# A change to a kernel

A Trainium2 kernel in raw Bass. Each change is traced through the code before it is run; then its result is given, and at the end why.

## The inputs

From the reference program:

~~~python
D_MODEL = 2048
BATCH = 1
SEQ = 256
DEPTH = 2
NORM_EPS = 1e-6
BLOCK = 128
LRU_WIDTH = 1024
LRU_BLOCKS = 8
LRU_BLOCK_DIM = LRU_WIDTH // LRU_BLOCKS
CONV_WIDTH = 4
LRU_C = 8.0
SWA_Q_HEADS = 16
SWA_KV_HEADS = 2
SWA_HEAD_DIM = 64
SWA_GROUP = SWA_Q_HEADS // SWA_KV_HEADS
SWA_WIDTH = SWA_Q_HEADS * SWA_HEAD_DIM
SWA_KV_WIDTH = SWA_KV_HEADS * SWA_HEAD_DIM
WINDOW = 128
EVEN_SPLITS = [LRU_WIDTH, LRU_WIDTH, SWA_WIDTH, SWA_KV_WIDTH, SWA_KV_WIDTH, SWA_WIDTH]
EVEN_IN = sum(EVEN_SPLITS)
EVEN_MIX = LRU_WIDTH + SWA_WIDTH
MLA_HEADS = 8
MLA_Q_RANK = 768
MLA_KV_RANK = 512
MLA_NOPE = 128
MLA_ROPE = 64
MLA_V = 128
MLA_WIDTH = MLA_HEADS * MLA_V
ROPE_THETA = 10000.0
DIFF_HEADS = 8
DIFF_QK = 64
DIFF_V = 2 * DIFF_QK
DIFF_QK_WIDTH = DIFF_HEADS * 2 * DIFF_QK
DIFF_WIDTH = DIFF_HEADS * DIFF_V
DIFF_LAYER_IDX = 1
DIFF_LAMBDA_INIT = 0.8 - 0.6 * math.exp(-0.3 * DIFF_LAYER_IDX)
ODD_IN = sum(ODD_SPLITS)
ODD_MIX = MLA_WIDTH + DIFF_WIDTH
GRID_W = 64
CTX_LEN = 256
def setup_inputs(seed=0):
    out = dict(first_inputs(seed))
    for name, value in second_inputs(seed + 1).items():
        if name != "x":
            out[name + "_2"] = value
    return out
def setup_inputs(seed=0):
    import zlib
    import numpy as np
    out = dict(_drawn_inputs(seed))
    spreads = {}
    factors = {'l0_gate_x_b': 8.0,
     'l0_gate_a_b': 8.0,
     'l0_sinks': 6.919,
     'l1_q_norm': 8.0,
     'l1_kv_norm': 8.0,
     'l1_lambda_q2': 4.414,
     'l1_lambda_k2': 3.03,
     'l1_subln': 4.736,
     'norm_w_2': 4.799,
     'final_norm_w_2': 2.816}
    for name, (base, spread) in spreads.items():
        noise = np.random.default_rng([zlib.crc32(name.encode()), seed]).standard_normal(out[name].shape)
        drawn = base * np.exp(spread * noise) if base else spread * noise
        out[name] = __import__('jax').numpy.asarray(drawn.astype(out[name].dtype))
    for name, factor in factors.items():
        out[name] = (out[name] * factor).astype(out[name].dtype)
    return out
~~~

## The kernel

This version passes the check below. Parts that the changes do not touch are left out, as marked.

~~~python
from contextlib import ExitStack
import numpy as np
import concourse.bass as bass
from concourse import mybir
F32 = mybir.dt.float32
F32R = mybir.dt.float32r
ALU = mybir.AluOpType
ACT = mybir.ActivationFunctionType
AX = mybir.AxisListType.X
ds = bass.ds
P = 128
T = 256
TT = T // P
D = 2048
KT = D // P
EPS = 1e-6
N_PARAM, N_MISC = (7, 7), 7
RING = 4
SLOT = 1152
LRU_W = 1024
SWA_Q, SWA_KV, SWA_D = 1024, 128, 64
C_K = 2 * LRU_W + SWA_Q
C_V = C_K + SWA_KV
C_G = C_V + SWA_KV
Q_RANK, KV_RANK, ROPE_D = 768, 512, 64
CQ_T, CKV_T = Q_RANK // P, KV_RANK // P
C_MG = Q_RANK + KV_RANK + ROPE_D
C_DIFF = C_MG + 1024
MLA_SCALE = float(192) ** -0.5
LAMBDA_INIT = 0.8 - 0.6 * float(np.exp(-0.3))
RET_H = 8
K_SCALE = float(128) ** -0.5
NEG = -1.0e30
STAGES = [("lru", 4, 8), ("kv", 1, 8), ("swa", 4, 8), ("out0", 4, 8),
          ("cq", 3, 8), ("diff", 4, 16), ("mla", 4, 8), ("out1", 4, 8),
          ("ret", 8, 16), ("four", 8, 8), ("out2", 4, 16), ("conv", 16, 16), ("out3", 4, 16)]
DMAS = {"lru": 2, "kv": 5, "swa": 2, "out0": 1, "cq": 1, "diff": 1, "mla": 1, "out1": 1,
        "ret": 2, "four": 2, "out2": 1, "conv": 1, "out3": 1}
COUNT = {s: n for s, n, _ in STAGES}
PIECES = {s: p for s, _, p in STAGES}
BANKS = {"diff": (0, 1, 2, 3), "mla": (2, 4, 0, 1, 3), "ret": (0, 2, 1, 3, 4), "conv": (0, 1, 2, 3)}
BANKS = {s: BANKS.get(s, (0, 1)) for s, _, _ in STAGES}
PAIRS = {"lru": ((0, 1), (2, 3)), "swa": ((2, 3), (0, 1)), "cq": ((0, 1), (2, 3)), "four": ((2, 3), (0, 1)),
         "out0": ((2, 3), (0, 1)), "out1": ((2, 3), (0, 1)), "out2": ((2, 3), (0, 1)), "out3": ((0, 1), (2, 3))}
FULLS = {s: 0 if s == "mla" else len(b) - 1 for s, b in BANKS.items()}
PIECE0, BANK0, FULL0, LAND0 = {}, {}, {}, {}
_g = _b = _f = _l = 0
for _s, _n, _p in STAGES:
    PIECE0[_s], BANK0[_s], FULL0[_s], LAND0[_s] = _g, _b, _f, _l
    _g, _b, _f = _g + _n * _p, _b + _n * len(BANKS[_s]), _f + _n * FULLS[_s]
    _l += _n * _p // RING * 16 * DMAS[_s]
ADA_RING, ADA_N, ADA_K = 4, 512, D // P
_units = [("swa", i, (0, 1, 5, 6)) for i in range(4)] + [("out0", i, range(8)) for i in (1, 2, 3)]
_units += [("cq", i, range(8)) for i in (1, 2)] + [("diff", i, (0, 1, 2, 3, 4, 9, 10, 11, 12, 13)) for i in range(4)]
_units += [("mla", i, (4, 5, 5, 6, 6, 7)) for i in (1, 2, 3)]
_units += [("out1", 0, (1, 3, 3, 4, 4, 5)), ("out1", 1, range(8))]
ADA_AT, ADA_SUM = {}, {}
_where = [(s, i, p) for s, i, ps in _units for p in ps]
for _n, _at in enumerate(_where):
    ADA_AT[_at] = ADA_AT.get(_at, ()) + (_n,)
_first = [(s, i) for s in ("swa", "out0", "cq", "diff", "mla", "out1") for i in range(COUNT[s])]
for _n in range(8):
# ... lines 63 to 69 stand in the diff
LOOPS["conv"] = [(0, 1), (1, 2), (2, 5), (5, 6), (6, 9), (9, 16)]
G_L0, G_L1, G_MOD, CONV_W, CONV_B, GX_B, GA_B, LAM = (
    (0, 0), (0, 16), (0, 32), (0, 64), (0, 96), (0, 104), (0, 112), (0, 120))
ADA_B, G_Q, G_KV, G_SUB, C_X = (1, 0), (1, 96), (1, 102), (1, 106), (1, 107)
CONV3_W, C_CTX = (2, 0), (2, 96)
def constants():
    f = np.float32
    ident = np.eye(P, dtype=f)
    i = np.arange(P)[:, None]
    j = np.arange(P)[None, :]
    causal = np.where(j <= i, 0.0, NEG).astype(f)
    before = np.where(j > i, 0.0, NEG).astype(f)
    zero = np.zeros((P, P), f)
    band = np.concatenate([causal, before, causal], 1)
    full = np.concatenate([causal, zero, causal], 1)
    pos = np.arange(T, dtype=f)
    def rotation(half):
        m = np.zeros((P, P), f)
        for d in range(half):
            m[half + d, d] = -1.0
            m[d, half + d] = 1.0
        return m
    def tables(ang):
        c, s = np.cos(ang).astype(f), np.sin(ang).astype(f)
        return np.concatenate([c, c], 0), np.concatenate([s, s], 0)
    freq = (f(10000.0) ** (-np.arange(32, dtype=f) / f(32))).astype(f)
    cos64, sin64 = tables((pos[None, :] * freq[:, None]).astype(f))
    rot = rotation(32)
    rot[64:, 64:] = rot[:64, :64]
    first = np.concatenate([ident, band, full, np.concatenate([cos64, cos64], 0),
                            np.concatenate([sin64, sin64], 0), rot], 1)
    inv = (f(10000.0) ** (-np.arange(32, dtype=f) / f(32))).astype(f)
    row = (np.arange(T) // 64).astype(f)
    col = (np.arange(T) % 64).astype(f)
    cos128, sin128 = tables(np.concatenate([row[None] * inv[:, None], col[None] * inv[:, None]], 0).astype(f))
    k = np.arange(T)
    ang = 2 * np.pi * ((k[:, None] * k[None, :]) % T) / T
    dc, dsn = (np.cos(ang) / 16).astype(f), (np.sin(ang) / 16).astype(f)
    cs = np.concatenate([dc, dsn], 1).reshape(2, P, 2 * T).transpose(1, 0, 2).reshape(P, -1)
    even, odd = dc[P:].copy(), -dsn[P:]
    even[0] *= 0.5
    odd[0] = dc[0]
    ns = np.concatenate([even, odd], 1)
    rel = (k[None, :] - k[:, None]).astype(f).reshape(2, P, T).transpose(1, 0, 2).reshape(P, -1)
    up = np.broadcast_to(pos + 1, (P, T))
    down = np.broadcast_to(T - pos, (P, T))
    left = np.concatenate([(T - 1 - k).reshape(2, P).T, k.reshape(2, P).T], 1).astype(f)
    second = np.concatenate([cs, ns, np.maximum(rel, 0), np.maximum(-rel, 0), cos128, sin128,
                             rotation(64), up, down, left], 1)
    return np.ascontiguousarray(first, dtype=f), np.ascontiguousarray(second, dtype=f)
def build(nc, d, out, stop_after=None):
    ctx = ExitStack()
    with ctx:
        phase = [ctx]
        def sb(name, shape, dt=F32):
            return phase[0].enter_context(nc.sbuf_tensor(name, shape, dt))
        sems = {}
        def sem(name):
            sems[name] = ctx.enter_context(nc.semaphore(name))
            return sems[name]
# ... lines 130 to 132 left out
        x = sb("x_res", [P, TT, D])
# ... lines 134 to 155 left out
        ada_ring = sb("ada_ring", [P, ADA_RING, ADA_N])
        acc_x = sb("acc_x", [P, 2, ADA_N])
        acc_c = sb("acc_c", [P, 2, ADA_N])
# ... lines 159 to 170 left out
        acc_x2 = sb("acc_x2", [P, ADA_N])
# ... lines 172 to 194 left out
        ada_ring2 = y[:, 16 * T:24 * T].rearrange("p (r n) -> p r n", r=ADA_RING)
        ada_ring3 = const_b[:, 1536:3584].rearrange("p (r n) -> p r n", r=ADA_RING)
# ... lines 197 to 220 left out
        s_au = sem("ada_piece_used")
        s_aps = sem("ada_cols_in_psum")
        s_acol = sem("ada_cols_read")
# ... lines 224 to 226 left out
        s_ctx = sem("ctx_landed")
        s_gain = sem("gain_landed")
        s_inv = sem("last_root_ready")
        s_first = sem("first_tokens_scaled")
        s_second = sem("last_tokens_scaled")
        s_out = sem("out_stored")
        s_set = sem("cleared")
        s_pps = sem("params_in_psum")
        s_pc = sem("params_ready")
        s_pe_ = sem("setup_exp")
        s_dec = sem("decay_logs")
        s_stw = sem("state_weights")
        s_n = {k: sem(f"norm_{k}") for k in ("sum", "mean", "root", "diag", "rows", "rows_sb", "psum", "tile", "hi", "lo")}
        s_added = sem("residual_added")
        s_fin = sem("tokens_scaled")
        s_yh = sem("mix_hi")
        s_yl = sem("mix_lo")
        s_gbias = sem("gate_bias_landed")
        S = {}
        for stage, names in {
            "lru": ("conv", "gates", "gate", "tanh", "sig", "y"),
            "swa": ("gate", "scores", "max", "exp", "prob", "probT", "probT_sb", "o", "y"),
            "cq": ("squares", "sums", "mean", "root", "gained", "hi", "lo"),
            "diff": ("gate", "scores", "max", "exp", "prob", "probT", "probT_sb", "o", "sq", "sum", "mean", "root", "y"),
            "mla": ("gate", "rot", "rope", "scores", "max", "exp", "prob", "probT", "probT_sb", "o", "y"),
            "ret": ("gate", "arg", "tables", "rot", "rope", "state", "state_sb", "scaled", "scores", "decayed",
                    "o", "sq", "mean", "root", "tok", "tokT", "y"),
            "four": ("gate", "folded", "cols", "cols_sb", "rows", "rows_sb", "o", "y"),
            "conv": ("prod", "turned", "y"),
        }.items():
            S[stage] = {k: sem(f"{stage}_{k}") for k in names}
        block = ctx.enter_context(nc.Block())
        order = [s for s, _, _ in STAGES]
        last = order if stop_after is None else order[:order.index(stop_after) + 1]
        def wanted(stage):
            return stage in last
        def stage_loop(eng, stage, unit, post, before):
            for first, end in LOOPS.get(stage, [(0, 1), (1, COUNT[stage])]):
                if end == first:
                    continue
                if end == first + 1:
                    unit(first, (lambda p: post(p, first - 1)) if first else before, first)
                else:
                    with eng.Fori(first, end) as i:
                        unit(i, lambda p: post(p, i - 1), first)
        def nothing(p):
            pass
        def squeezed(post, i):
            def hook(p):
                post(2 * p, i)
                post(2 * p + 1, i)
            return hook
        def placed(steps):
            def hook(p):
                for step in steps.get(p, ()):
                    step()
            return hook
        NORM_BANKS = {0: 0, 1: 8, 3: 16, 4: 24, 5: 32}
        def ada_steps(stage, first, i, p):
            if (stage, first, p) in ADA_AT:
# ... lines 287 to 299 stand in the diff
                at = (7, 10, 13) if stage == "diff" else (6, 3, 6) if stage == "cq" else (7, 5, 7)
                return n, 4 * n, at[0], acc_x[:, n % 2, :], acc_c[:, n % 2, :], at[1], at[2], None
# ... lines 302 to 309 stand in the diff
        FOURS = [(4 * q, 4) for q in range(4)]
        GROUPS = {"out0": FOURS, "out1": [FOURS[0], FOURS[2], FOURS[3], FOURS[1]]}
        GROUPS["out2"] = GROUPS["out3"] = [(2 * q, 2) for q in range(8)] + [(KT + f, n) for f, n in FOURS]
        MIX0 = {"out0": 0, "out1": 4, "out2": 8, "out3": 20}
        def out_cols(i):
            return i * -512 + (D - 512)
        NORM_OF = {"lru": 0, "cq": 1, "ret": 4, "conv": 5}
        def out_pair(stage, p):
            return (0, 1, 4, 5, 6, 7, 2, 3)[p] if stage == "out1" else p
        @block.sync
        def _(sp):
            for t in range(TT):
                sp.dma_start(x[:, t, :], d["x"][0, t * P:(t + 1) * P, :]).then_inc(s_x[t], 16)
            def two_blocks(t, src):
                return lambda r: r[:, 512 * t:512 * t + 512].rearrange("p (s n) -> p s n", s=2), src
            def sources(stage, i, p):
                if stage == "lru":
                    w = d["l0_w_in"][:, 0:2 * LRU_W].rearrange("(t p) (s n) -> p t s n", p=P, s=2)
                    return [two_blocks(t, w[:, 2 * p + t, :, ds(256 * i, 256)]) for t in range(2)]
                if stage == "kv":
                    w = d["l0_w_in"].rearrange("(t p) n -> p t n", p=P)
                    kk = w[:, 2 * p:2 * p + 2, C_K:C_K + SWA_KV].rearrange("p t (g n) -> p t g n", g=2)
                    def dup(t, n):
                        return lambda r: r[:, t * 384:t * 384 + 256].rearrange("p (g u n) -> p g u n", g=2, u=2)\
                            [:, :, n, :]
                    return [(dup(t, n), kk[:, t, :, :]) for t in range(2) for n in range(2)] + [
                        (lambda r: r[:, 0:768].rearrange("p (t c) -> p t c", t=2)[:, :, 256:384],
                         w[:, 2 * p:2 * p + 2, C_V:C_V + SWA_KV])]
                if stage == "swa":
                    w = d["l0_w_in"].rearrange("(t p) n -> p t n", p=P)
                    def part(n):
                        return lambda r: r[:, 0:1024].rearrange("p (t s n) -> p t s n", t=2, s=2)[:, :, n, :]
                    return [(part(0), w[:, 2 * p:2 * p + 2, ds(256 * i + 2 * LRU_W, 256)]),
                            (part(1), w[:, 2 * p:2 * p + 2, ds(256 * i + C_G, 256)])]
                if stage in ("out0", "out1", "out2", "out3"):
                    name = {"out0": "l0_w_out", "out1": "l1_w_out", "out2": "ev_w_out_2", "out3": "od_w_out_2"}[stage]
                    w = d[name]
                    if len(w.shape) == 3:
                        w = w.rearrange("o k n -> (o k) n")
                    w = w.rearrange("(t p) n -> p t n", p=P)
                    return [(lambda r: r[:, 0:1024].rearrange("p (t n) -> p t n", t=2),
                             w[:, 2 * out_pair(stage, p):2 * out_pair(stage, p) + 2, ds(out_cols(i), 512)])]
                if stage == "cq":
                    w = d["l1_w_in"].rearrange("(t p) n -> p t n", p=P)
                    n = 320 if isinstance(i, int) and i == 2 else 512
                    return [(lambda r: r[:, 0:2 * n].rearrange("p (t n) -> p t n", t=2),
                             w[:, 2 * p:2 * p + 2, ds(512 * i, n)])]
                if stage == "diff":
                    w = d["l1_w_in"][:, C_DIFF:C_DIFF + 4096].rearrange("(t p) (s n) -> p t s n", p=P, s=4)
                    return [(lambda r: r[:, 0:1024].rearrange("p (s n) -> p s n", s=4), w[:, p, :, ds(256 * i, 256)])]
                if stage == "mla":
                    if p < 4:
                        w = d["l1_w_in"].rearrange("(t p) n -> p t n", p=P)
                        return [(lambda r: r[:, 0:1024].rearrange("p (t n) -> p t n", t=4),
                                 w[:, 4 * p:4 * p + 4, ds(256 * i + C_MG, 256)])]
                    if p < 6:
                        w = d["l1_w_ukv"].rearrange("(t p) n -> p t n", p=P)
                        return [(lambda r: r[:, 0:1024].rearrange("p (t n) -> p t n", t=2),
                                 w[:, 2 * (p - 4):2 * (p - 4) + 2, ds(512 * i, 512)])]
                    w = d["l1_w_uq"].rearrange("(t p) n -> p t n", p=P)
                    return [(lambda r: r[:, 0:1152].rearrange("p (t n) -> p t n", t=3),
                             w[:, 3 * (p - 6):3 * (p - 6) + 3, ds(384 * i, 384)])]
                if stage == "ret":
                    w = d["ev_w_in_2"].rearrange("o (t p) n -> p (o t) n", p=P)
                    qk = w[:, :, 0:2048].rearrange("p t (s n) -> p t s n", s=2)
                    vg = w[:, :, 2048:6144].rearrange("p t (s n) -> p t s n", s=2)
                    return [(lambda r: r[:, 0:256].rearrange("p (s n) -> p s n", s=2), qk[:, p, :, ds(128 * i, 128)]),
                            (lambda r: r[:, 256:768].rearrange("p (s n) -> p s n", s=2), vg[:, p, :, ds(256 * i, 256)])]
                if stage == "four":
                    w = d["ev_w_in_2"].rearrange("o (t p) n -> p (o t) n", p=P)[:, :, 6144:10240]\
                        .rearrange("p t (s n) -> p t s n", s=2)
                    return [two_blocks(t, w[:, 2 * p + t, :, ds(256 * i, 256)]) for t in range(2)]
                w = d["od_w_in_2"].rearrange("o (t p) (s n) -> p (o t) s n", p=P, s=4)
                return [(lambda r: r[:, 0:1024].rearrange("p (s n) -> p s n", s=4), w[:, p, :, ds(256 * i, 256)])]
            def load_ada(stage, i, a, k):
# ... lines 385 to 392 stand in the diff
            def unit(stage):
                def load(i, hook, first=0):
                    for p in range(PIECES[stage]):
                        g = PIECE0[stage] + PIECES[stage] * i + p
                        pieces = sources(stage, i, p)
                        if not isinstance(g, int) or g >= RING:
                            sp.wait_ge(s_lo, g - (RING - 1))
                        for dst, src in pieces:
                            sp.dma_start(dst(w_raw[:, p % RING, :]), src).then_inc(s_w[p % RING], 16)
                        for a, k in ada_steps(stage, first, i, p):
                            if stage == "ret" and first == 0 and k == 0:
                                sp.wait_ge(s_n["psum"], NORM_BANKS[3] + 8)
                            if stage == "four" and first == 1 and k == 0:
                                sp.wait_ge(S["ret"]["o"], COUNT["ret"])
                            load_ada(stage, i, a, k)
                return load
            for stage in last:
                stage_loop(sp, stage, unit(stage), lambda p, i: None, nothing)
            if stop_after is None:
                for h in range(2):
                    for t in range(TT):
                        sp.wait_ge((s_first, s_second)[t], h + 1)
                        sp.dma_start(out[0, t * P:(t + 1) * P, h * D // 2:(h + 1) * D // 2],
                                     x[:, t, h * D // 2:(h + 1) * D // 2]).then_inc(s_out, 16)
                sp.wait_ge(s_out, 16 * 2 * TT)
        def view(ap, *dims):
            names = " ".join("abc"[:len(dims)])
            return ap.rearrange(f"p ({names}) -> p {names}", **dict(zip("abc", dims)))
        def norm_scratch(k):
            scratch, n = (scr_a, 4) if k < 2 else (scr_b, 8)
            return (view(scratch[:, 0:512 * n], n, 512), view(scratch[:, 512 * n:512 * n + 256], TT, P),
                    scratch[:, 512 * n + 256:512 * n + 512])
        lru_x = view(scr_a[:, 0:518], 2, 259)
        lru_xc, lru_g, lru_gi, lru_gr, lru_r, lru_u, lru_sg = (
            scr_a[:, 518 + 512 * n:1030 + 512 * n] for n in range(7))
        gate_w = scr_a[:, 4102:4614].rearrange("p (b w n) -> p b w n", b=2, w=2)
        swa_q, swa_g = scr_a[:, 0:512], scr_a[:, 512:1024]
        swa_k, swa_v = scr_a[:, 1024:1280], view(scr_a[:, 1280:1408], TT, 64)
        swa_s, swa_t = scr_a[:, 1408:2944], scr_a[:, 2944:4480]
        at_q, at_k, at_v, at_g = (scr_a[:, 512 * n:512 * n + 512] for n in range(4))
        dif_s, dif_t = scr_a[:, 2048:3584], scr_a[:, 3584:4352]
        dif_o, dif_sq, dif_r = scr_a[:, 2048:2560], scr_a[:, 2560:3072], scr_a[:, 3072:3584]
        cq_r = view(scr_a[:, 3584:4096], 2, T)
        cq_sq = view(y[:, 0:(CQ_T + CKV_T) * T], CQ_T + CKV_T, T)
        mla_s, mla_t = scr_a[:, 2048:2816], scr_a[:, 2816:3584]
        mla_qr0, mla_qr = scr_a[:, 3584:3840], scr_a[:, 4096:4352]
        ret_qk, ret_tmp, _, _, ret_kc, ret_vc, ret_S, ret_D, ret_xi = (
            scr_b[:, 512 * n:512 * n + 512] for n in range(9))
        ret_vg = view(scr_b[:, 1024:2048], TT, 2 * T)
        ret_sq, ret_tok = ret_kc, ret_vc
        four_u, four_g = scr_b[:, 0:512], scr_b[:, 512:1024]
        four_c, four_f = view(scr_b[:, 1024:1536], 2, T), view(scr_b[:, 2048:2560], 2, T)
        four_e, four_o = view(scr_b[:, 1536:1792], 2, P), view(scr_b[:, 1792:2048], 2, P)
        conv_gc, conv_prod = view(scr_b[:, 0:1024], TT, 512), view(scr_b[:, 1024:2048], TT, 512)
        conv_y = scr_b[:, 2048:2560]
        gate_rows = scr_b[:, 2560:4608]
        out_t = view(scr_b[:, 0:1024], TT, 512)
        def pcol(which, n, width=1):
            tile, first = which
            return pc[:, tile, ds(first + n, width)]
        def landed(eng, stage, i, p):
            per = 16 * DMAS[stage]
            eng.wait_ge(s_w[p % RING], LAND0[stage] + per * (i * (PIECES[stage] // RING) + p // RING + 1))
        def width(stage, i):
            return {"kv": 768, "ret": 768, "mla": None}.get(stage, 1024)
# ... lines 458 to 492 left out
        def mix_dst(stage, kt):
            if stage == "out0" and kt < 8:
                return cn, kt
            second = stage in ("out2", "out3") and not (isinstance(kt, int) and kt >= KT)
            return (act2, kt) if second else (act, kt % KT)
        @block.gpsimd
        def _(pool):
# ... lines 500 to 516 left out
            if wanted("ret"):
# ... lines 518 to 520 left out
                pool.wait_ge(s_acol, ADA_RET)
                pool.dma_start(const_b[:, :], d["const_b"]).then_inc(s_cb, 16)
            if wanted("four"):
# ... lines 524 to 527 left out
                pool.dma_start(gate_rows, d["ada_b_2"][0, 2 * D:3 * D].partition_broadcast(P)).then_inc(s_gbias, 16)
# ... lines 529 to 532 left out
            if wanted("conv"):
                pool.wait_ge(s_n["lo"], NORM_BANKS[5] + 8)
                pool.dma_start(gate_rows, d["ada_b_2"][1, 2 * D:3 * D].partition_broadcast(P)).then_inc(s_gbias, 16)
# ... lines 536 to 539 left out
        def _(sc):
# ... lines 541 to 554 left out
            def norm_sums(k, src, ready):
                for t in range(TT):
                    ready(t)
                    nc.scalar.drain()
                    last = nc.scalar.activation(scr_a[:, 0:D] if k == 0 else junk, src[:, t, :], ACT.Square,
# ... lines 560 to 581 left out
            def out_sums(stage):
                def added(i):
# ... lines 584 to 586 left out
                    else:
                        sc.wait_ge(s_added, (0 if stage == "out2" else COUNT["out2"]) + i + 1)
# ... lines 589 to 912 left out
                        mix("out1", p - 6)
                stage_loop(sc, "mla", split("mla"), mla_and_mix, squeezed(diff, COUNT["diff"] - 1))
            if wanted("out1"):
                n = COUNT["mla"] - 1
                post1, sums1 = out_sums("out1")
                stage_loop(sc, "out1", split("out1"), post1, placed({
                    0: mixes("out1", 2),
                    2: [step(mla, 2, n), step(mla, 4, n)],
                    5: [step(mla, 6, n)],
                    6: [y_ready("mla"), *mixes("out1", 3)]}))
            if wanted("ret"):
                stage_loop(sc, "ret", split("ret"), ret, placed({
                    **norm_steps([second_block], 4, act, shift(ada_x, 0)), 0: [context_root], 10: [decay_to_end], 14: [lambda: sc.wait_ge(s_stw, 2)]}))
            if wanted("four"):
                def four_and_mix(p, i):
                    four(p, i)
                    if p == 5:
                        sc.wait_ge(S["ret"]["y"], COUNT["ret"] + 1)
                        mix_pair(i)
                stage_loop(sc, "four", split("four"), four_and_mix, squeezed(ret, COUNT["ret"] - 1))
            if wanted("out2"):
                n = COUNT["four"] - 1
                post2, sums2 = out_sums("out2")
                stage_loop(sc, "out2", split("out2"), post2, placed({
                    1: [lambda: mix_pair(KT // 2 - 1), step(four, 2, n)],
                    3: [step(four, 4, n), projections_through("out2"), *mixes("out2", 8, 9)],
                    4: mixes("out2", 10),
                    5: [step(four, 6, n)],
                    7: [y_ready("four"), *mixes("out2", 11)]}))
            if wanted("conv"):
                def conv_and_mix(p, i):
                    conv(p, i)
                    if p == 10:
                        mix_pair(i - 8)
                split("conv")(0, placed(after_out(5, sums2, shift(ada_x, 48))))
                with sc.Fori(1, 9) as i:
                    split("conv")(i, lambda p: conv(p, i - 1))
                with sc.Fori(9, COUNT["conv"]) as i:
                    split("conv")(i, lambda p: conv_and_mix(p, i - 1))
            if wanted("out3"):
                n = COUNT["conv"] - 1
                post3, sums3 = out_sums("out3")
                stage_loop(sc, "out3", split("out3"), post3, placed({
                    1: [lambda: mix_pair(KT // 2 - 1)],
                    2: [step(conv, 2, n), projections_through("out3"), *mixes("out3", 8, 9)],
                    4: mixes("out3", 10),
                    8: [y_ready("conv"), *mixes("out3", 11)]}))
                sums3()
                norm_root(6)
                sc.wait_ge(s_inv, 1)
                for h in range(2):
                    half = slice(h * D // 2, (h + 1) * D // 2)
                    copy(x[:, 0, half], gained[:, 0, half], scale=stat[:, 3, 0:1]).then_inc(s_first, 1)
        @block.vector
        def _(ve):
            drain = nc.vector.drain
            tt = nc.vector.tensor_tensor
            stt = nc.vector.scalar_tensor_tensor
            ts = nc.vector.tensor_scalar
            def ada_column(stage, group):
# ... lines 973 to 979 stand in the diff
                r = tt(ada_x[:, ds(first, 4)], PS[:, bank, 500:504], pcol(ADA_B, first, 4), ALU.add)
                if c is not None:
# ... lines 982 to 988 stand in the diff
                    sums = ((1, acc_c[:, n, :]), (0, acc_x[:, n, :]))
                ve.wait_ge(s_aw[k % ADA_RING], (a - k) * 4 + 16 * (k // ADA_RING + 1))
                w = ada_ring_of(stage)[:, k % ADA_RING, :]
                for c, acc in sums:
                    cond = silu_c[:, c, k:k + 1]
                    if k == 0:
                        last = ts(acc, w, cond, None, ALU.mult)
                    else:
                        last = stt(acc, w, cond, acc, ALU.mult, ALU.add)
                last.then_inc(s_au, 1)
                drain()
            def split(stage):
                def run(i, hook, first=0):
                    for p in range(PIECES[stage]):
                        g = pieces_before(stage, i) + p
                        ve.wait_ge(s_hi, g + 1)
                        for dst, src in layouts(stage, i, p):
                            last = tt(dst(w_lo[:, p % RING, :]), src(w_raw[:, p % RING, :]),
                                      dst(w_hi[:, p % RING, :]).bitcast(F32), ALU.subtract)
                        last.then_inc(s_lo, 1)
                        hook(p)
                        group = ada_group(stage, first, i)
                        if group and p == group[6]:
                            ada_column(stage, group)
                        for a, k in ada_steps(stage, first, i, p):
                            ada_step(stage, a, k)
                return run
            def root(k):
                ve.wait_ge(s_n["sum"], SUMS[k] + 1)
                if k in (1, 2, 5, 6):
                    nc.vector.tensor_reduce(stat[:, 0, :], parts[:, :, :], AX, ALU.add)
                    drain()
                ts(stat[:, 1, :], stat[:, 0, :], 1.0 / D, EPS, ALU.mult, ALU.add).then_inc(s_n["mean"], 1)
                ve.wait_ge(s_n["root"], SUMS[k] + 1)
                nc.vector.reciprocal(stat[:, 3, :], stat[:, 2, :])
                drain()
                tt(stat[:, 2, :], stat[:, 3, :], stat[:, 3, :], ALU.mult)
                drain()
                tt(stat[:, 2, :], stat[:, 2, :], stat[:, 1, :], ALU.mult)
                drain()
                ts(stat[:, 2, :], stat[:, 2, :], -0.5, 1.5, ALU.mult, ALU.add)
                drain()
                tt(stat[:, 3, :], stat[:, 3, :], stat[:, 2, :], ALU.mult)
                drain()
            def diagonals(k):
                diag = norm_scratch(k)[1]
                for t in range(TT):
                    last = ts(diag[:, t, :], ident[:, :], stat[:, 3, t:t + 1], None, ALU.mult)
                last.then_inc(s_n["diag"], 1)
            def tiles(k, gain, bias, order):
                buffers, _, roots = norm_scratch(k)
                for n in order:
                    tmp = buffers[:, n % buffers.shape[1], :]
                    ve.wait_ge(s_n["psum"], NORM_BANKS[k] + (7 if n < 7 else 8))
                    for h in range(2):
                        f, dst, src = 2 * n + h, tmp[:, h * T:(h + 1) * T], PS[:, n, h * T:(h + 1) * T]
                        if k == 3:
                            last = ts(dst, src, gain(f), bias(f), ALU.mult, ALU.add)
                        else:
                            last = stt(dst, src, gain(f), roots, ALU.mult, ALU.mult)
# ... lines 1049 to 1339 left out
                ve.sem_inc(S["conv"][name], 1)
# ... lines 1341 to 1428 left out
            def last_block():
                add2(2, COUNT["out2"] - 1)
# ... lines 1431 to 1439 left out
            steps = {p: [lambda p=p: normed(*norm0, (0, 1) if p == 0 else (p + 1,))] for p in range(7)}
            split("lru")(0, placed({**steps, 5: [*steps[5], lambda_sums], 6: [*steps[6], clear_history]}))
# ... lines 1442 to 1485 left out
            if wanted("four"):
                def four_and_mix(p, i):
                    four(p, i)
                    if p == 5:
                        mix_pair("out2", i)
                stage_loop(ve, "four", split("four"), four_and_mix, squeezed(ret, COUNT["ret"] - 1))
            if wanted("out2"):
                add2 = out_of("out2")
                stage_loop(ve, "out2", split("out2"), add2, placed({
                    0: [step(four, 0, COUNT["four"] - 1)],
                    1: [lambda: mix_pair("out2", KT // 2 - 1)],
                    3: mixes("out2", 8, 9),
                    4: mixes("out2", 10),
                    7: [step(four, 7, COUNT["four"] - 1), *mixes("out2", 11)]}))
# ... lines 1500 to 1504 left out
                split("conv")(0, placed(norm_steps(last_block, *norm5)))
# ... lines 1506 to 1508 left out
            if wanted("out3"):
# ... lines 1510 to 1519 left out
                for h in range(2):
                    half = slice(h * D // 2, (h + 1) * D // 2)
                    ts(x[:, 1, half], gained[:, 1, half], stat[:, 3, 1:2], None, ALU.mult).then_inc(s_second, 1)
        @block.tensor
        def _(te):
# ... lines 1525 to 1546 left out
            def enter(stage, i, n):
                v = bank_count(stage, i - 1, n) if not isinstance(i, int) or i > 0 else BANK0[stage]
                if stage in PAIRS:
                    first = {"lru": (0, 0), "swa": (bank_count("lru", 3, n), BANK0["swa"]),
# ... lines 1551 to 1553 left out
                             "out2": (bank_count("four", 6, n), bank_count("four", 7, n)),
# ... lines 1555 to 1690 left out
            def ada_sums(group):
                n, _, bank, x_sum, c_sum, _, _, row = group
                te.wait_ge(s_au, ADA_K * (n + 1))
# ... lines 1694 to 1879 left out
            def ret(p, i):
                s = S["ret"]
                if p == 1:
                    te.wait_ge(s_free, all_left("ret", i))
                    te.wait_ge(s["y"], i + 1)
                    mm(bank(5), rot128, ret_qk, start=True, stop=True, skip_group_check=True).then_inc(s["rot"], 1)
                    kc, vc = view(ret_kc, 4, P), halves(ret_vc)
                    for n in range(2):
                        for t in range(TT):
                            r = mm(half(6, n), kc[:, 2 * n + t, :], vc[:, t, :], start=t == 0, stop=t == TT - 1,
                                   skip_group_check=True)
                    r.then_inc(s["state"], 1)
                if p == 5:
                    te.wait_ge(s["rope"], i + 1)
                    te.wait_ge(s_acol, i + ADA_RET + 1)
                    for j in range(TT):
                        r = mm(half(7, j), ret_qk[:, T + j * P:T + (j + 1) * P], ret_qk[:, 0:T], start=True, stop=True,
                               skip_group_check=True)
                    r.then_inc(s["scores"], 1)
                if p == 7:
                    te.wait_ge(s["decayed"], i + 1)
                    te.wait_ge(s["scaled"], i + 1)
                    te.wait_ge(s["state_sb"], i + 1)
                    sd, xi = halves(ret_tmp), halves(ret_xi)
                    for t in range(TT):
                        at = slice(t * P, (t + 1) * P)
                        terms = [(sd[:, j, at], ret_vg[:, j, 0:T]) for j in range(TT)]
                        terms += [(xi[:, n, at], ret_S[:, n * T:(n + 1) * T]) for n in range(2)]
                        for m, (a, b) in enumerate(terms):
                            r = mm(half(5, t), a, b, start=m == 0, stop=m == 3, skip_group_check=True)
                    r.then_inc(s["o"], 1)
                if p == 12:
                    te.wait_ge(s["tok"], i + 1)
                    for e in range(2):
                        for t in range(TT):
                            r = nc.tensor.transpose(PS[:, 6, e * T + t * P:e * T + (t + 1) * P],
                                                    halves(ret_tok)[:, t, e * P:(e + 1) * P], ident[:, :])
                    r.then_inc(s["tokT"], 1)
            def four(p, i):
                s = S["four"]
                if p == 0:
                    te.wait_ge(s["y"], i + 1)
                if p == 1:
                    te.wait_ge(s["folded"], i + 1)
                    te.wait_ge(s["y"], i + 1)
                    u = halves(four_u)
                    for n, (part, first) in enumerate(((four_e, 0), (four_o, T))):
                        for c in range(2):
                            r = mm(PS[:, 4 + n, 0:T], part[:, c, :], dft[:, c, first:first + T], start=c == 0,
                                   stop=n == 0 and c == 1, skip_group_check=True)
                    for c in range(2):
                        r = mm(PS[0:1, 5, 0:T], u[:, c, 0:1], dft[:, c, 0:T], start=False, stop=c == 1,
                               skip_group_check=True)
                    r.then_inc(s["cols"], 1)
                if p == 3:
                    te.wait_ge(s["cols_sb"], i + 1)
                    for e in range(2):
                        for n in range(2):
                            r = mm(half(6, e), four_c[:, n, e * P:(e + 1) * P], dft_fold[:, n, :], start=n == 0,
                                   stop=n == 1, skip_group_check=True)
# ... lines 1940 to 1947 stand in the diff
                            r = mm(half(7, e), fno[:, c, e * P:(e + 1) * P], four_f[:, c, :], start=c == 0,
                                   stop=c == 1, skip_group_check=True)
                    r.then_inc(s["o"], 1)
            def conv(p, i):
                s = S["conv"]
                if p == 3:
                    te.wait_ge(s["prod"], i + 2)
                    te.wait_ge(s["y"], i + 1)
                    for part in range(2):
                        for t in range(TT):
                            for q in range(2):
                                c = part * T + q * P
                                r = nc.tensor.transpose(PS[:, 4 + part, q * T + t * P:q * T + (t + 1) * P],
                                                        conv_prod[:, t, c:c + P], ident[:, :])
                    r.then_inc(s["turned"], 1)
            def none(p, i):
                pass
            te.wait_ge(s_set, 1)
            te.wait_ge(s_ident, 16)
            def first_columns():
                te.wait_ge(s_par[0], 16 * N_PARAM[0])
                nc.tensor.transpose(PS[:, 7, T:T + P], prow[:, 0, :], ident[:, :]).then_inc(s_pps, 1)
            def other_columns():
                te.wait_ge(s_par[1], 16 * N_PARAM[1])
                for t in range(2):
                    r = nc.tensor.transpose(PS[:, 7, t * P:(t + 1) * P], prow[:, 1 + t, :], ident[:, :])
                r.then_inc(s_pps, 1)
            def step(post, n, i):
                return lambda: post(n, i)
            norm(0, x, lambda: [te.wait_ge(s_x[t], 16) for t in range(TT)], first_columns)
            stage_loop(te, "lru", run("lru"), lru, placed({7: [other_columns]}))
            if wanted("kv"):
                run("kv")(0, lambda p: lru(p, COUNT["lru"] - 1))
                stage_loop(te, "swa", run("swa"), swa, kv)
            if wanted("out0"):
                n = COUNT["swa"] - 1
                swa(0, n)
                stage_loop(te, "out0", run("out0"), none, placed({2: [step(swa, 4, n)], 4: [step(swa, 6, n)]}))
            if wanted("cq"):
                def first_columns():
                    te.wait_ge(s_free, all_left("out0", 2))
                    te.wait_ge(s_acol, 2)
                norm(1, x, first_columns, lambda: te.wait_ge(s_free, BANK0["cq"]))
                run("cq")(0, nothing, 0)
                run("cq")(1, nothing, 1)
                run("cq")(2, nothing, 2)
            if wanted("diff"):
                stage_loop(te, "diff", run("diff"), diff, cq_end)
                stage_loop(te, "mla", run("mla"), mla, squeezed(diff, COUNT["diff"] - 1))
            if wanted("out1"):
                n = COUNT["mla"] - 1
                te.wait_ge(s_acol, 6)
                mla(0, n)
                mla(1, n)
                stage_loop(te, "out1", run("out1"), none, placed({2: [step(mla, 4, n)], 4: [step(mla, 6, n)]}))
            if wanted("ret"):
                def context():
                    te.wait_ge(s_ctx, 16)
                    te.wait_ge(s_acol, ADA_RET)
                def tokens_scaled():
# ... lines 2008 to 2013 left out
            if wanted("out2"):
                n = COUNT["four"] - 1
                stage_loop(te, "out2", run("out2"), none, placed({
                    1: [step(four, 1, n)], 3: [step(four, 3, n)], 5: [step(four, 5, n)]}))
            if wanted("conv"):
                def first_columns():
                    te.wait_ge(s_added, COUNT["out2"] - 1)
                    te.wait_ge(s_acol, ADA_CONV)
                norm(5, x, first_columns, lambda: te.wait_ge(s_added, COUNT["out2"]))
# ... lines 2023 to 2031 left out
def kernel(**inputs):
# ... lines 2033 to 2039 left out
    out = nc.dram_tensor("out_0", (1, T, D), F32, kind="ExternalOutput").ap()
# ... lines 2041 to 2043 left out
~~~

## The check

Each version is built for the chip and then run in the instruction-level simulator with its race detector on. The run must end, and the outputs must be finite and agree with the reference within bounds. A version can fail by a data race, a semaphore race, a deadlock, NaN or inf, wrong values, a read of memory that it has not written, or a refusal by the build. The simulator fills memory that was never written with NaN and refuses most reads of bytes that still belong to an earlier tile.

## Change 1, to the kernel above

~~~diff
--- before.py
+++ after.py
@@ -63,7 +63,8 @@
     _s, _i, _p = _where[ADA_K * (_n + 1) - 1]
     ADA_SUM[_first[_first.index((_s, _i)) + 1]] = _n
 SIXTEENTHS = {2: (0,), 3: (1, 2), 4: (3,), 5: (4, 5), **{p: (p,) for p in range(6, 16)}}
-EIGHTHS = {2: (0, 1), 3: (2, 3, 4), 4: (5, 6, 7), 5: (8, 9, 10), 6: (11, 12, 13), 7: (14, 15)}
+FIRST_STEPS = {p: (p - 2,) for p in range(2, 8)}
+OTHER_STEPS = {**{p: (p + 6,) for p in range(6)}, 6: (12, 13), 7: (14, 15)}
 ADA_RET, ADA_FOUR, ADA_CONV, ADA_END = 8, 16, 20, 24
 LOOPS = {s: [(i, i + 1) for i in range(COUNT[s])] for s in ("lru", "swa", "out0", "cq", "diff", "mla", "out1", "four",
                                                                 "out2", "out3")}
@@ -287,13 +288,15 @@
                 return [(a, a % ADA_K) for a in ADA_AT[stage, first, p]]
             if stage == "ret":
                 return [(ADA_K * (i + ADA_RET) + q, q) for q in SIXTEENTHS.get(p, ())]
-            if stage == "four" and 1 <= first < 5:
-                return [(ADA_K * (i - 1 + ADA_FOUR) + q, q) for q in EIGHTHS.get(p, ())]
+            if stage == "four" and first >= 1 or stage == "out2" and first == 0 and p < 8:
+                n = (i - 1) // 2 if stage == "four" else 3
+                steps = FIRST_STEPS if stage == "four" and i % 2 else OTHER_STEPS
+                return [(ADA_K * (ADA_FOUR + n) + q, q) for q in steps.get(p, ())]
             if stage == "conv" and 1 <= first < 5:
                 return [(ADA_K * (i - 1 + ADA_CONV) + q, q) for q in SIXTEENTHS.get(p, ())]
             return []
         def ada_ring_of(stage):
-            return {"ret": ada_ring2, "four": ada_ring3, "conv": ada_ring3}.get(stage, ada_ring)
+            return {"ret": ada_ring2, "four": ada_ring3, "out2": ada_ring3, "conv": ada_ring3}.get(stage, ada_ring)
         def ada_group(stage, first, i):
             if (stage, first) in ADA_SUM:
                 n = ADA_SUM[stage, first]
@@ -302,8 +305,9 @@
             if stage == "ret" and first > 0 or stage == "four" and first == 0:
                 n = i - 1 if stage == "ret" else COUNT["ret"] - 1
                 return n + ADA_RET, 4 * n + 48, 7, acc_x2, None, 0, 2, None
-            if stage == "four" and 2 <= first < 6:
-                return i - 2 + ADA_FOUR, None, 7, acc_x2, None, 1, 2, i - 2
+            if stage == "four" and first in (3, 5, 7) or stage == "out2" and first == 1:
+                n = (i - 3) // 2 if stage == "four" else 3
+                return n + ADA_FOUR, None, 7, acc_x2, None, 1, 2, 3 - n
             if stage == "conv" and 2 <= first < 6:
                 return i - 2 + ADA_CONV, None, 7, acc_x2, None, 0, 2, i - 2
             return None
@@ -385,8 +389,11 @@
                 if not isinstance(a, int) or a >= ADA_RING:
                     sp.wait_ge(s_au, a - (ADA_RING - 1))
                 layer = 1 if stage in ("ret", "conv") else 0
-                first = {"ret": i * ADA_N, "four": (i - 1) * ADA_N + 2 * D, "conv": (i - 1) * ADA_N + 2 * D}
-                first = first[stage] if stage in first else a // ADA_K * ADA_N
+                if stage in ("four", "out2"):
+                    first = 3 * D - ADA_N * (a // ADA_K - ADA_FOUR + 1)
+                else:
+                    first = {"ret": i * ADA_N, "conv": (i - 1) * ADA_N + 2 * D}
+                    first = first[stage] if stage in first else a // ADA_K * ADA_N
                 w = d["ada_w_2"].rearrange("l (t p) n -> p l t n", p=P)
                 sp.dma_start(ada_ring_of(stage)[:, k % ADA_RING, :], w[:, layer, k, ds(first, ADA_N)])\
                     .then_inc(s_aw[k % ADA_RING], 16)
@@ -973,7 +980,7 @@
                 n, first, bank, _, c, _, _, row = group
                 ve.wait_ge(s_aps, n + 1)
                 if row is not None:
-                    ve.wait_ge(s_gbias, 16 if stage == "four" else 32)
+                    ve.wait_ge(s_gbias, 32 if stage == "conv" else 16)
                     rows = gate_rows[:, ds(row * ADA_N, ADA_N)]
                     tt(rows, PS[:, bank, :], rows, ALU.add).then_inc(s_acol, 1)
                     return
@@ -982,7 +989,7 @@
                     r = tt(ada_c[:, ds(first, 4)], PS[:, bank, 504:508], pcol(ADA_B, first, 4), ALU.add)
                 r.then_inc(s_acol, 1)
             def ada_step(stage, a, k):
-                if stage in ("ret", "four", "conv"):
+                if stage in ("ret", "four", "out2", "conv"):
                     sums = ((0, acc_x2[:, :]),)
                 else:
                     n = a // ADA_K % 2
@@ -1940,8 +1947,8 @@
                     r.then_inc(s["rows"], 1)
                 if p == 5:
                     te.wait_ge(s["rows_sb"], i + 1)
-                    if 2 <= i < 6:
-                        te.wait_ge(s_acol, i - 2 + ADA_FOUR + 1)
+                    if i in (3, 5, 7):
+                        te.wait_ge(s_acol, (i - 3) // 2 + ADA_FOUR + 1)
                     te.wait_ge(s_fno, 16 * i + 16)
                     for e in range(2):
                         for c in range(2):
~~~

### Trace

1. Hunks in order.
   - `EIGHTHS` is replaced by `FIRST_STEPS` and `OTHER_STEPS`.
   - `ada_steps` spreads each of the four layer-0 gate groups over two units, the last ending in `out2` unit 0.
   - `ada_ring_of` gives `out2` the `ada_ring3` slice of `const_b`.
   - `ada_group` moves the sums (bank 7, `acc_x2`) to `four` units 3, 5, 7 and `out2` unit 1, with row `3 - n`.
   - `load_ada` changes the source column.
   - `ada_column` changes the `s_gbias` test.
   - `ada_step` sends `out2` to `acc_x2`.
   - The tensor queue's `s_acol` wait in `four` is conditioned anew.

2. Step coverage. `LOOPS` for `four` and `out2` lists single units, so `first == i` and both are integers.
   - Unit 1: n=0, `FIRST_STEPS`, p=2..7 gives q=0..5.
   - Unit 2: n=(2-1)//2=0, `OTHER_STEPS`, p=0..5 gives q=6..11, p=6 gives 12,13, p=7 gives 14,15.
   - Units 3 and 4 give n=1, units 5 and 6 give n=2, unit 7 gives n=3 with q=0..5.
   - `out2` unit 0: n=3. The conditional `stage == "four" and i % 2` is false there, so q=6..15 at p=0..7.

   Every group gets 16 steps, once each and in order. Numbers a run from 256 to 319, and `conv` starts at 16*20=320. There is no gap.

3. Columns and rows. The load takes `3 * D - 512 * (n + 1)`. For n=0 that is 5632 = 2D+1536, which is row 3. For n=3 it is 4096 = 2D, which is row 0. `ada_group` returns `3 - n`, so the bias row and the weights match. `layer` stays 0 for both stages. Does the consumer want this order? `out_cols(i)` is 1536 for i=0 and 0 for i=3, so `out2` block 0 needs row 3 and block 3 needs row 0. Row 3 is written in `four` unit 3, row 2 in unit 5, row 1 in unit 7, row 0 in `out2` unit 1 at p=2. Posts trail by one unit, so block 0 is added from unit 1 on, block 1 from unit 2, and block 3 in `last_block` under `conv`. Each row is written earlier on the vector queue than its addition.

4. A same-engine read after write needs more than program order, by the Trainium skill's Vector engine page (the DRAIN section). Row 0 is written in `out2` unit 1 with no `drain()` directly after it. Its reader is `last_block`, two whole units later, with many vector instructions in between; block 0's additions in unit 1 touch row 3. The body of `out_of` is left out, so whether it has a wait of its own cannot be seen. The distance for rows 3, 2 and 1 is at least a unit also.

5. Ring semaphores. The vector waits `(a - k) * 4 + 16 * (k // 4 + 1)`. For a=256, k=0: 1024+16. Each earlier group gave every slot 4 loads of 16 = 64, and 16 groups give 1024. For a=319, k=15: 304*4+64=1280, the total after 20 groups on slot 3. For a slot to be refilled, sync waits `s_au >= a - 3`, which means step a-4 has been read. The count is exact and only one load per slot is outstanding.

6. Can sync stall the loop? In `out2` unit 0 at p=7, q=15 needs step 11 finished, which the vector does at p=5. Pieces 5 and earlier were already issued before this wait, and so were their gate loads. At `four` unit 3 p=2, q=0 of group 17 needs step 12 of group 16, done in unit 2 at p=6. The first load still carries the `S["ret"]["o"]` wait, since `first == 1 and k == 0` still happens at p=2. No cycle forms.

7. `acc_x2` reuse. At unit 3: tensor at p=1 waits `s_au >= 16*17 = 272`, the end of group 16, reached in unit 2 at p=7. The vector at p=2 runs `ada_column` with `s_aps >= 17` before `ada_step` k=0 overwrites `acc_x2`. The order inside `split` is column first, then steps. Unit 1 starts after the last `ret` column in unit 0 p=2. `out2` unit 1 waits 320, reached at `out2` unit 0 p=7, and `conv` unit 1 writes `acc_x2` much later. All reuse is closed by the `s_aps` wait.

8. Is bank 7 free when the sums arrive? In units 3, 5, 7 the post is `four(p, u-1)`. Its p=0 waits `s["y"] >= i + 1`, which covers the previous output's consumer, as for the earlier unit-2 sums. In `out2` unit 1, the last user is `four(5, 7)` at unit 0 p=5. The vector's `step(four, 7, ...)` at p=7 precedes step 319 on its own queue, and tensor waits for that step. `out2` unit 0 also needs the mixes of the final `y` pair, behind `y_ready("four")`. The projection matmuls of `out2` use banks 0 to 3 by `BANKS` and `PAIRS`. Bank 7 is not shared with them.

9. The other direction: does `four(5, i)` overwrite bank 7 before the vector has read the sums? With i = u-1, unit 3 runs `four(5, 2)`, which now has no `s_acol` wait; `four(5, 3)` in unit 4 waits 17, already met. The suspicion is a missing order for units 3, 5, 7. In the earlier version the wait at `four(5, 2)` asked for 17, while unit 3's own sum raised 18, and `four(5, 1)` in unit 2 had none, so that wait never did this job. What remains is `rows_sb >= i + 1` and the piece handshake `s_lo`: the vector's increments for pieces 3 to 5 follow its p=2 column on a strict FIFO queue. The tensor `run` body and the writer of `rows_sb` are left out, so the exact line cannot be quoted. The dependence shape equals that of the old unit 2. If the tensor loop instead passes i = u, the new wait matches the sum exactly: unit 3 waits 17, 5 waits 18, 7 waits 19.

10. Deadlock through these waits? `four(5, 7)` in `out2` unit 0 asks for 19, and unit 7's column is the third gate group, value 19. Norm 5 asks for `ADA_CONV` = 20, raised in `out2` unit 1 at p=2, before `conv`. That wait also guards bank 7 before the norm's transposes.

11. Lifetime of memory now used in `out2`. `ada_ring3` is `const_b[:, 1536:3584]`; the transform tables used by `four` occupy 0 to 1536, the rest belongs to `ret`. `acc_x2` is its own tensor. `gate_rows` is 2560:4608 of `scr_b` and `out_t` is 0:1024, so they are disjoint. The `junk` target of the squares is left out; nothing printed puts it there. The next gate bias DMA waits for `NORM_BANKS[5] + 8` on `lo`, after `last_block`. `s_gbias` for `out2` asks 16, right for the first bias load.

12. Weighing. No printed line yields a wrong index, count or cycle. The riskiest new access is the bank 7 sum in `out2` unit 1, closed by `te.wait_ge(s_au, ADA_K * (n + 1))` = 320 after `step(four, 7, ...)`. Second is bank 7 in units 3, 5, 7, where the ordering rests on unseen handshakes. If something fails, a race there is likeliest. The forecast is a pass.

Verdict before the run: it passes the check (chance of passing: 82 in 100).

### Result

The version passed the check. It also gave the right result on a Trainium2 chip.

## Why change 1 passed

A near version failed with a data race:

~~~text
RaceCondition: Single-core race (core 0)
READ(acc_x2) without proper synchronization with prior op WRITE(acc_x2) which is DVE instruction #1412, but this READ is only synchronized with DVE instructions through #1409.
Prior Instruction I-7667 : DVE TensorScalarPtr wait:S[ada_landed0]>=1104 out=[dt.float32@acc_x2_set:[[512, 128], [1, 512]]] in=[dt.float32@const_b_set+1536:[[3716, 128], [1, 512]], dt.float32@silu_c_set:[[32, 128], [1, 1]]] op0=AluOpType.mult reverse0=False op1=AluOpType.bypass reverse1=False apply_transpose=False is_tensor_scalar_addr=False is_scalar_tensor_tensor=False is_tensor_tensor_scan=False negate_second_output=False  update:S[ada_piece_used]++1
[cut]
~~~

From that version to this one:

~~~diff
--- before.py
+++ after.py
@@ -64,4 +64,6 @@
     ADA_SUM[_first[_first.index((_s, _i)) + 1]] = _n
 SIXTEENTHS = {2: (0,), 3: (1, 2), 4: (3,), 5: (4, 5), **{p: (p,) for p in range(6, 16)}}
+FIRST_STEPS = {p: (p - 2,) for p in range(2, 8)}
+OTHER_STEPS = {**{p: (p + 6,) for p in range(6)}, 6: (12, 13), 7: (14, 15)}
 ADA_RET, ADA_FOUR, ADA_CONV, ADA_END = 8, 16, 20, 24
 LOOPS = {s: [(i, i + 1) for i in range(COUNT[s])] for s in ("lru", "swa", "out0", "cq", "diff", "mla", "out1", "four",
@@ -288,6 +290,7 @@
                 return [(ADA_K * (i + ADA_RET) + q, q) for q in SIXTEENTHS.get(p, ())]
             if stage == "four" and first >= 1 or stage == "out2" and first == 0 and p < 8:
-                n = 8 * (i - 1 if stage == "four" else COUNT["four"] - 1) + p
-                return [(ADA_K * ADA_FOUR + n, n % ADA_K)]
+                n = (i - 1) // 2 if stage == "four" else 3
+                steps = FIRST_STEPS if stage == "four" and i % 2 else OTHER_STEPS
+                return [(ADA_K * (ADA_FOUR + n) + q, q) for q in steps.get(p, ())]
             if stage == "conv" and 1 <= first < 5:
                 return [(ADA_K * (i - 1 + ADA_CONV) + q, q) for q in SIXTEENTHS.get(p, ())]
~~~

The easiest place to break is the single accumulator `acc_x2`. Tensor reads it for group 16 in `four` unit 3, and the vector queue restarts it there for group 17.

In `split`, `ada_column` runs at `p == group[6]`, which is 2, before the `ada_steps` of the same piece. The column waits `ve.wait_ge(s_aps, n + 1)`, so tensor has read `acc_x2`. `FIRST_STEPS` starts at p=2, so k=0 of the next group falls behind that wait. The same holds in units 5 and 7.

The near version used `n = 8 * (i - 1 ...) + p`. At unit 3, p=0 this gives step 272, k=0 of group 17. Its wait is 1088 + 16 = 1104, the value in the message, and its op is a plain `mult` into `acc_x2`. It ran at p=0, ahead of the column at p=2. The wait right before Tensor's read asks only for `s_au` 272, the end of group 16, and the message has the READ synchronized only through DVE #1409, so #1412 was unordered with it. The message cuts off the reading instruction; it is likely the sum over `acc_x2` for group 16.

The deciding rule is a write-after-read across engines: it needs a semaphore wait. It follows from the code and the message.

The trace in hindsight. The forecast was right. Step 7 decided it: column first, then steps, with `s_aps >= 17` before k=0 of group 17. Step 12 ranks bank 7 as riskiest, though the near version failed on `acc_x2`. Recounted: steps 256 to 319, waits 1040 and 1280, `s_au` 272 and 320, `s_acol` 17 to 20.

Step 9 rests on left-out lines (tensor `run`, the writer of `rows_sb`). Its alternative, "passes i = u", is a guess that fits poorly with `step(four, 5, n)` for n=7 in `out2`. Steps 4, 8 and 11 also lean on unprinted parts. The simulator pass settles the bank 7 race doubt for the checker; the separate chip run gave the right result.

To carry over. When accumulation steps are rescheduled over loop units, place the first overwriting step of each group against the wait that shows the previous group's reader has finished, piece by piece, at each unit where groups meet.
